# A change to a kernel

A Trainium2 kernel in raw Bass for eight cores. Each change is traced through the code before it is run; then its result is given, and at the end why.

## The inputs

From the reference program:

~~~python
D_MODEL = 1024
BATCH = 1
SEQ = 1024
DEPTH = 1
MIX_WIDTH = D_MODEL
ATTN_WIDTH = MIX_WIDTH // 2
POOL_WIDTH = MIX_WIDTH - ATTN_WIDTH
N_DIFF_HEADS = 4
DIFF_HEAD_DIM = ATTN_WIDTH // N_DIFF_HEADS // 2
DIFF_V_DIM = 2 * DIFF_HEAD_DIM
POOL_WINDOWS = (2, 4, 8, 16)
N_POOL_GROUPS = len(POOL_WINDOWS)
POOL_GROUP_DIM = POOL_WIDTH // N_POOL_GROUPS
IN_WIDTH = 3 * ATTN_WIDTH + POOL_WIDTH
FF_MULTIPLE = 256
D_FF = ((8 * D_MODEL + 3 * FF_MULTIPLE - 1) // (3 * FF_MULTIPLE)) * FF_MULTIPLE
Q_BLOCK = 128
NORM_EPS = 1e-5
kernel_name = "hymba_diffattn_multiscale_pool_block"
_drawn_inputs = setup_inputs
def setup_inputs(seed: int = 0) -> dict:
    key = jax.random.key(seed)
    ks = jax.random.split(key, 14)
    f32 = jnp.float32
    def nrm(k, shape, fan_in):
        return jax.random.normal(k, shape, f32) * (fan_in ** -0.5)
    def gain(k, shape):
        return 1.0 + 0.02 * jax.random.normal(k, shape, f32)
    return {
        "x": jax.random.normal(ks[0], (BATCH, SEQ, D_MODEL), f32),
        "norm1_g": gain(ks[1], (DEPTH, D_MODEL)),
        "w_in": nrm(ks[2], (DEPTH, D_MODEL, IN_WIDTH), D_MODEL),
        "lam_qk": 0.1 * jax.random.normal(ks[3], (DEPTH, 4, DIFF_HEAD_DIM), f32),
        "subln_g": gain(ks[4], (DEPTH, DIFF_V_DIM)),
        "pool_w": nrm(ks[5], (DEPTH, N_POOL_GROUPS, POOL_GROUP_DIM, POOL_GROUP_DIM), POOL_GROUP_DIM),
        "pool_scale": gain(ks[6], (DEPTH, POOL_WIDTH)),
        "w_out": nrm(ks[7], (DEPTH, MIX_WIDTH, D_MODEL), MIX_WIDTH),
        "norm2_g": gain(ks[8], (DEPTH, D_MODEL)),
        "w_gate": nrm(ks[9], (DEPTH, D_MODEL, D_FF), D_MODEL),
        "w_up": nrm(ks[10], (DEPTH, D_MODEL, D_FF), D_MODEL),
        "w_down": nrm(ks[11], (DEPTH, D_FF, D_MODEL), D_FF),
        "final_g": gain(ks[12], (D_MODEL,)),
    }
def setup_inputs(seed=0):
    import zlib
    import numpy as np
    out = dict(_drawn_inputs(seed))
    spreads = {}
    factors = {'lam_qk': 8.0, 'subln_g': 5.884, 'pool_scale': 5.288, 'norm2_g': 5.004, 'final_g': 2.894}
    for name, (base, spread) in spreads.items():
        noise = np.random.default_rng([zlib.crc32(name.encode()), seed]).standard_normal(out[name].shape)
        drawn = base * np.exp(spread * noise) if base else spread * noise
        out[name] = __import__('jax').numpy.asarray(drawn.astype(out[name].dtype))
    for name, factor in factors.items():
        out[name] = (out[name] * factor).astype(out[name].dtype)
    return out
~~~

## The kernel

This version passes the check below. Parts that the changes do not touch are left out, as marked.

~~~python
import math
from contextlib import ExitStack
import numpy as np
import concourse.bass as bass
from concourse import mybir
F32 = mybir.dt.float32
F32R = mybir.dt.float32r
ALU = mybir.AluOpType
ACT = mybir.ActivationFunctionType
CORES = 8
P = 128
BANK = 512
KIB = 1024
SEQ = D = 1024
HD = 64
H = G = 4
FF = 2816
NT = SEQ // P
KD = D // P
HALF = SEQ // 2
ATTN = H * P
POOL_WINDOWS = (2, 4, 8, 16)
NORM_EPS = 1e-5
LAMBDA_INIT = 0.8 - 0.6 * math.exp(-0.3 * 0)
SCALE = HD ** -0.5
# ... lines 26 to 28 left out
RUNS = 4
RUN = P // RUNS
STRETCH = SEQ // RUNS
HALO = max(POOL_WINDOWS)
SEEN = HALO + RUN
OWN = RUNS * SEEN
OTILE = OWN // 2
SPLIT = 6
FC = 256
NCH = FF // FC
FB = FC // P
GU_SLOTS, DN_SLOTS, DN_HIGH = 5, 4, 3
def hybrid_block(nc, x_all, x_cols, x_own, x_res, w_q, w_k01, w_k23, w_v, w_u, w_out, w_gu, w_dn, g1_col, g2, gf, lam,
                 subln_col, pool_w, pscale_col, q_pos, k_pos, inv_count, out):
    with ExitStack() as ctx:
        def sem(name):
            return ctx.enter_context(nc.semaphore(name))
        def at(name, offset, shape, dt=F32):
            return nc.alloc_sbuf_tensor_at(name, [P, *shape], dt, offset=offset)
        RA = 2 * KIB
        RB = RA + 64 * KIB
        RC = RB + 64 * KIB
        RD = RC + 32 * KIB
        RE = RD + 28 * KIB
        RF = RE + 16 * KIB
        xT_raw = at("xT_raw", RA, [KD, SEQ])
        xT_lo = at("xT_lo", RA, [KD, SEQ], F32R)
        xT_hi = at("xT_hi", RA + 32 * KIB, [KD, SEQ], F32R)
# ... lines 57 to 59 left out
        uT = [at(f"uT{b}", RA + 56 * KIB + b * 1536, [2, OWN]) for b in range(2)]
# ... lines 61 to 65 left out
        hTo = at("hTo", RB + 56 * KIB, [KD, OWN])
# ... lines 67 to 69 left out
        wk01_high = at("wk01_high", RC + 8 * KIB, [KD, 2 * P], F32R)
        wk23_raw = [at(f"wk{h}_raw", RC + 16 * KIB + (h - 2) * 8 * KIB, [KD, P]) for h in (2, 3)]
        wk23_low = [at(f"wk{h}_low", RC + 16 * KIB + (h - 2) * 8 * KIB, [KD, P], F32R) for h in (2, 3)]
        wk23_high = [at(f"wk{h}_high", RC + 20 * KIB + (h - 2) * 8 * KIB, [KD, P], F32R) for h in (2, 3)]
        prob = at("prob", RC, [2, 2, SEQ])
        zT = at("zT", RC + 16 * KIB, [KD, H * P])
        silu_g = at("silu_g", RC + 16 * KIB, [2, FC])
        gated = at("gated", RC + 18 * KIB, [2, FC])
        act_hi = at("act_hi", RC + 20 * KIB, [2, FC], F32R)
        act_lo = at("act_lo", RC + 22 * KIB, [2, FC], F32R)
        a_n = at("a_n", RC + 28 * KIB, [H, P])
        sq_junk = [at("sq_junk0", RD, [D]), at("sq_junk1", RD + 8 * KIB, [D])]
        kpos = at("kpos", RD + 4 * KIB, [SEQ])
        xo_junk_v = at("xo_junk_v", RD + 12 * KIB, [D])
        xo = at("xo", RD + 16 * KIB, [2, D])
        xo_junk = at("xo_junk", RD + 24 * KIB, [D])
        attT_hi = at("attT_hi", RD, [SPLIT, H, P], F32R)
# ... lines 87 to 96 stand in the diff
        h2n = at("h2n", RE, [D])
        h2T_hi = at("h2T_hi", RE + 4 * KIB, [KD, P], F32R)
        h2T_lo = at("h2T_lo", RE + 8 * KIB, [KD, P], F32R)
        y_out = at("y_out", RE + 12 * KIB, [D])
        mask = at("mask", RF, [SEQ])
# ... lines 102 to 109 stand in the diff
        ident = at("ident", RF + 14 * KIB, [P])
        small = [RF + 14 * KIB + 512]
        def tiny(name, n):
            offset, small[0] = small[0], small[0] + 32 * -(-n // 8)
            return at(name, offset, [n])
        g1c, pscale, sub_gain = tiny("g1c", KD), tiny("pscale", G), tiny("sub_gain", 2)
        qpos, mhalf = tiny("qpos", 2), tiny("mhalf", NT)
        lam_sum, lam_exp, neg_lam = tiny("lam_sum", 2), tiny("lam_exp", 2), tiny("neg_lam", 2)
        ss_o, ms_o, rs_o = tiny("ss_o", 2), tiny("ms_o", 2), tiny("rs_o", 2)
        ss_x, ms_x, rs_x = tiny("ss_x", NT), tiny("ms_x", NT), tiny("rs_x", NT)
        smax, nbias, lsum = tiny("smax", 2 * H), tiny("nbias", 2 * H), tiny("lsum", 2 * H)
        eps_l, rl2, l1_lam, cc = tiny("eps_l", H), tiny("rl2", H), tiny("l1_lam", H), tiny("cc", H)
        ss_a, ms_a, sc_a = tiny("ss_a", H), tiny("ms_a", H), tiny("sc_a", H)
        ss_2, ms_2, rs_2 = tiny("ss_2", 2), tiny("ms_2", 2), tiny("rs_2", 2)
        ss_3, ms_3, rs_3 = tiny("ss_3", 3), tiny("ms_3", 3), tiny("rs_3", 2)
        lam_at = -(-small[0] // KIB) * KIB
# ... lines 126 to 133 stand in the diff
        dn_raw = [at(f"dn_raw{i}", o, [FB, D]) for i, o in enumerate(dn_at)]
        dn_low = [at(f"dn_low{i}", o, [FB, D], F32R) for i, o in enumerate(dn_at)]
        gu_high = [at(f"gu_high{i}", o, [KD, 2 * FC], F32R) for i, o in enumerate(gu_hi_at)]
        dn_high = [at(f"dn_high{i}", o, [FB, D], F32R) for i, o in enumerate(dn_hi_at)]
# ... lines 138 to 146 stand in the diff
            return 2 * h + half + 1
        def rooted(t):
            return 1 if t < 4 else 2 if t < 6 else 3
        WO_PARTS = (slice(4, 6), slice(0, 2), slice(2, 4), slice(6, 8))
        LAST_PARTS = (slice(0, HALF), slice(HALF, HALF + 256), slice(HALF + 256, D))
        def out_cols(cols):
            return PS[:, cols.start // BANK, cols.start % BANK:(cols.stop - 1) % BANK + 1]
        def runs(ap):
            return ap.rearrange("p (r n) -> p r n", r=RUNS)
        def u_cols(g):
            return slice(HALO - POOL_WINDOWS[g], SEEN)
        xo_here = [sem(f"xo_here{i}") for i in range(2)]
# ... lines 159 to 165 stand in the diff
        wo_here = [sem(f"wo_here{i}") for i in range(4)]
        gu_here = [[sem(f"gu_here{s}_{i}") for i in range(2)] for s in range(GU_SLOTS)]
        dn_here = [sem(f"dn_here{s}") for s in range(DN_SLOTS)]
        ident_set, mhalf_set, poolc, dvec = sem("ident_set"), sem("mhalf_set"), sem("poolc"), sem("dvec")
        sq_o, sq_o_v, pow_o, xon_ready, xo_mm, hto_a, hto_v = (
# ... lines 171 to 180 stand in the diff
        t_mm, t_hi, t_lo = sem("t_mm"), sem("t_hi"), sem("t_lo")
        z_mm, z_even, z_odd, a_mm = sem("z_mm"), sem("z_even"), sem("z_odd"), sem("a_mm")
        sq_a, sq_a_v, ms_a_ready, pow_a, an_ready, at_mm, at_hi, at_lo = (
            sem("sq_a"), sem("sq_a_v"), sem("ms_a_ready"), sem("pow_a"), sem("an_ready"), sem("at_mm"), sem("at_hi"), sem("at_lo"))
        wo_hi, wo_lo, o_mm = sem("wo_hi"), sem("wo_lo"), sem("o_mm")
        x2_ready, sq_2, pow_2, h2_ready = sem("x2_ready"), sem("sq_2"), sem("pow_2"), sem("h2_ready")
        h2_mm, h2_hi, h2_lo = sem("h2_mm"), sem("h2_hi"), sem("h2_lo")
        gu_hi, gu_lo, dn_hi, dn_lo = sem("gu_hi"), sem("gu_lo"), sem("dn_hi"), sem("dn_lo")
        gu_mm, silu_done, gated_ready, ft_mm, act_hi_ready, act_lo_ready = (
            sem("gu_mm"), sem("silu_done"), sem("gated_ready"), sem("ft_mm"), sem("act_hi_ready"), sem("act_lo_ready"))
        d_mm, y_sum, y_gain, sq_3, pow_3, out_done = (
            sem("d_mm"), sem("y_sum"), sem("y_gain"), sem("sq_3"), sem("pow_3"), sem("out_done"))
        y_ready = [sem(f"y_ready{i}") for i in range(2)]
        def halves(i):
            return slice(i * HALF, (i + 1) * HALF)
        def block_cols(i):
            return slice(i * P, (i + 1) * P)
# ... lines 198 to 201 left out
        def _(sp):
            def load_xt(n):
                k, cols = xt_part(n)
                sp.dma_start(xT_raw[:, k, cols], x_cols[k, :, cols]).then_inc(xt_here[n], 16)
            def load_wk01(i):
                ks = slice(2 * i, 2 * i + 2)
                sp.dma_start(wk01_raw[:, ks, :], w_k01[:, ks, :]).then_inc(wk_here[i], 16)
            def load_wk23(h):
# ... lines 210 to 215 stand in the diff
            load_xt(1)
            load_xt(2)
# ... lines 218 to 247 stand in the diff
                    sp.wait_ge(gu_mm, c - GU_SLOTS + 1)
                for i in range(2):
                    ks = slice(4 * i, 4 * i + 4)
                    sp.dma_start(gu_raw[c % GU_SLOTS][:, ks, :], w_gu[c, :, ks, :]).then_inc(gu_here[c % GU_SLOTS][i], 16)
            def load_dn(c):
                if c >= DN_SLOTS:
                    sp.wait_ge(d_mm, c - DN_SLOTS + 1)
                sp.dma_start(dn_raw[c % DN_SLOTS][:, :, :], w_dn[c]).then_inc(dn_here[c % DN_SLOTS], 16)
            sp.wait_ge(s_read, 2 * H)
# ... lines 257 to 266 stand in the diff
            for c in range(2, NCH):
                if c + 1 < NCH:
                    load_gu(c + 1)
                load_dn(c)
                if c == 2:
                    sp.wait_ge(h2_ready, 2)
                    sp.dma_start(gf_row[:, :], gf.to_broadcast([P, D])).then_inc(gf_here, 16)
            for i in range(2):
                sp.wait_ge(y_ready[i], 1)
                sp.dma_start(out[:, halves(i)], y_out[:, halves(i)]).then_inc(out_done, 16)
            sp.wait_ge(out_done, 32)
        @block.gpsimd
        def _(gp):
# ... lines 280 to 292 left out
            rows = slice(0, OTILE)
# ... lines 294 to 311 left out
        def _(act):
# ... lines 313 to 317 left out
            def high_wk23(h):
                act.wait_ge(wk_here[2 + h], 16)
                nc.scalar.copy(wk23_high[h - 2][:, :, :], wk23_raw[h - 2][:, :, :]).then_inc(wk_hi, 1)
            def high_xt(n):
                k, cols = xt_part(n)
                act.wait_ge(xt_here[n], 16)
                nc.scalar.activation(xT_hi[:, k, cols], xT_raw[:, k, cols], ACT.Copy, scale=g1c[:, k:k + 1]).then_inc(xt_hi, 1)
            def square_x(t):
                act.wait_ge(x_here[t], 16)
                if t >= 2:
                    act.wait_ge(sq_x, t - 1)
                nc.scalar.activation(sq_junk[t % 2][:, :], xn[:, t, :], ACT.Square, accum_out=ss_x[:, t:t + 1]).then_inc(sq_x, 1)
            def high_h(t):
                act.wait_ge(pow_x, rooted(t))
# ... lines 332 to 341 stand in the diff
                    act.wait_ge(nb_ready, i + 1)
                    nc.scalar.activation(prob[:, h % 2, r, :], prob[:, h % 2, r, :], ACT.Exp, bias=nbias[:, i:i + 1],
                                         scale=SCALE, accum_out=lsum[:, i:i + 1]).then_inc(exp_done, 1)
            def high_t(h):
                if h == 0:
                    act.wait_ge(s_mm, 2)
                for b in range(2):
                    act.wait_ge(t_mm, 2 * h + b + 1)
                    blocks = bank(T_BANK + b).rearrange("p (n c) -> p n c", c=P)
                    n = min(SPLIT - 4 * b, 4)
# ... lines 352 to 363 stand in the diff
                for g in range(G):
                    nc.scalar.activation(mix_hi[:, H + g, :], bank(Y_BANK)[:, block_cols(g)], ACT.Copy,
                                         scale=pscale[:, g:g + 1]).then_inc(y_hi, 1)
            act.wait_ge(g1_here, 16)
            high_wk01(0)
            high_xt(0)
            high_xt(1)
            high_xt(2)
# ... lines 372 to 423 stand in the diff
                if i == 3:
                    act.wait_ge(y_mm, 1)
                nc.scalar.copy(wo_high[:, WO_PARTS[i], :], wo_raw[:, WO_PARTS[i], :]).then_inc(wo_hi, 1)
            def high_gu(c, i):
                ks = slice(4 * i, 4 * i + 4)
# ... lines 429 to 433 left out
                nc.scalar.copy(gu_high[c % 2][:, ks, :], gu_raw[c % GU_SLOTS][:, ks, :]).then_inc(gu_hi, 1)
# ... lines 435 to 452 left out
            for h in range(2):
                nc.scalar.activation(a_n[:, h, :], bank(A_BANK + h)[:, 0:P], ACT.Square,
                                     accum_out=ss_a[:, h:h + 1]).then_inc(sq_a, 1)
            high_gu(0, 1)
            act.wait_ge(at_mm, 1)
            nc.scalar.activation(mix_hi[:, 0:H, :], bank(AT_BANK).rearrange("p (h c) -> p h c", c=P), ACT.Copy,
                                 scale=sub_gain[:, 0:1]).then_inc(at_hi, 1)
# ... lines 460 to 496 left out
            for i, cols in enumerate(LAST_PARTS):
                act.wait_ge(y_sum, i + 1)
                nc.scalar.activation(h2n[:, cols], x2[:, cols], ACT.Square, scale=D ** -0.5,
                                     accum_out=ss_3[:, i:i + 1]).then_inc(sq_3, 1)
# ... lines 501 to 504 left out
        def _(ve):
# ... lines 506 to 515 left out
            def low_wk23(h):
                ve.wait_ge(wk_hi, 3 + h)
                nc.vector.tensor_tensor(wk23_low[h - 2][:, :, :], wk23_raw[h - 2][:, :, :],
                                        wk23_high[h - 2][:, :, :].bitcast(F32), ALU.subtract).then_inc(wk_lo, 1)
            def low_xt(n):
                k, cols = xt_part(n)
                ve.wait_ge(xt_hi, n + 1)
                nc.vector.scalar_tensor_tensor(out=xT_lo[:, k, cols], in0=xT_raw[:, k, cols], scalar=g1c[:, k:k + 1],
                                               in1=xT_hi[:, k, cols].bitcast(F32), op0=ALU.mult,
                                               op1=ALU.subtract).then_inc(xt_lo, 1)
            def low_h(t):
                ve.wait_ge(hn_hi, t + 1)
                nc.vector.scalar_tensor_tensor(out=xn_lo[:, t, :], in0=xn[:, t, :], scalar=rs_x[:, t:t + 1],
                                               in1=xn_hi[:, t, :].bitcast(F32), op0=ALU.mult,
                                               op1=ALU.subtract).then_inc(hn_lo, 1)
            def late_h(t):
# ... lines 532 to 545 stand in the diff
                first = HALO - w + 2
                ve.wait_ge(u_ready, g + 1)
                link(nc.vector.tensor_tensor(win[0][:, :, first:SEEN], u[:, :, first:SEEN], u[:, :, first - 1:SEEN - 1], ALU.add))
                a, reach = 0, 2
                while reach < w:
                    first += reach
                    link(nc.vector.tensor_tensor(win[1 - a][:, :, first:SEEN], win[a][:, :, first:SEEN],
# ... lines 553 to 556 left out
                nc.vector.tensor_tensor(runs(resid[:, g, :]), mean, u[:, :, HALO:SEEN], ALU.subtract).then_inc(res_ready, 1)
                ve.wait_ge(res_ready, g + 1)
            def mask_max(h):
                ve.wait_ge(s_mm, h + 1)
                if h >= 2:
                    ve.wait_ge(t_mm, 2 * (h - 1))
                for r in range(2):
                    i = 2 * h + r
                    nc.vector.tensor_tensor_reduce(
                        out=prob[:, h % 2, r, :],
                        in0=PS[:, S_BANK + 2 * r:S_BANK + 2 * r + 2, :].rearrange("p b n -> p (b n)"),
                        in1=mask[:, :], scale=1.0, scalar=LOWEST, op0=ALU.add, op1=ALU.max,
                        accum_out=smax[:, i:i + 1]).then_inc(s_read, 1)
                    ve.wait_ge(s_read, i + 1)
                    nc.vector.tensor_scalar(nbias[:, i:i + 1], smax[:, i:i + 1], -SCALE, None, ALU.mult).then_inc(nb_ready, 1)
            def combine(h):
                ve.wait_ge(exp_done, 2 * h + 1)
                link(nc.vector.tensor_scalar(l1_lam[:, h:h + 1], lsum[:, 2 * h:2 * h + 1], neg_lam[:, 0:1], None, ALU.mult))
                ve.wait_ge(exp_done, 2 * h + 2)
                link(nc.vector.reciprocal(rl2[:, h:h + 1], lsum[:, 2 * h + 1:2 * h + 2]))
                link(nc.vector.tensor_tensor(cc[:, h:h + 1], rl2[:, h:h + 1], l1_lam[:, h:h + 1], ALU.mult))
                for b in range(2):
                    nc.vector.scalar_tensor_tensor(out=prob[:, h % 2, 0, halves(b)], in0=prob[:, h % 2, 1, halves(b)],
                                                   scalar=cc[:, h:h + 1], in1=prob[:, h % 2, 0, halves(b)], op0=ALU.mult,
                                                   op1=ALU.add).then_inc(att_ready, 1)
            def low_t(h):
                for b in range(2):
                    n = min(SPLIT - 4 * b, 4)
                    ve.wait_ge(t_hi, 3 * h + (3 if b else 1))
                    blocks = bank(T_BANK + b).rearrange("p (n c) -> p n c", c=P)[:, 0:n, :]
                    nc.vector.tensor_tensor(attT_lo[:, 4 * b:4 * b + n, h, :], blocks,
                                            attT_hi[:, 4 * b:4 * b + n, h, :].bitcast(F32), ALU.subtract).then_inc(t_lo, 1)
            low_wk01(0)
            low_xt(0)
            low_xt(1)
            low_xt(2)
# ... lines 593 to 665 stand in the diff
            ve.wait_ge(inv_here, 16)
            pooling(0)
            pooling(1)
            def low_wo(i):
                ve.wait_ge(wo_hi, i + 1)
                nc.vector.tensor_tensor(wo_low[:, WO_PARTS[i], :], wo_raw[:, WO_PARTS[i], :],
                                        wo_high[:, WO_PARTS[i], :].bitcast(F32), ALU.subtract).then_inc(wo_lo, 1)
# ... lines 673 to 694 left out
            for h in range(2, H):
                nc.vector.tensor_tensor_reduce(out=h2n[:, block_cols(h)], in0=a_n[:, h, :], in1=a_n[:, h, :],
                                               scale=1.0, scalar=0.0, op0=ALU.mult, op1=ALU.add,
                                               accum_out=ss_a[:, h:h + 1]).then_inc(sq_a_v, 1)
# ... lines 699 to 773 left out
        def _(pe):
            def three(dst, a_hi, a_lo, b_hi, b_lo, start, stop):
                nc.tensor.matmul(dst, a_hi, b_hi, start=start, stop=False)
                nc.tensor.matmul(dst, a_hi, b_lo, start=False, stop=False)
                return nc.tensor.matmul(dst, a_lo, b_hi, start=False, stop=stop)
            def two_halves(banks, a_hi, a_lo, b_hi, b_lo, start, stop):
                for a, b, first, last in ((a_hi, b_hi, start, False), (a_hi, b_lo, False, False), (a_lo, b_hi, False, stop)):
                    mm = [nc.tensor.matmul(bank(banks + i), a, b[:, halves(i)], start=first, stop=last) for i in range(2)]
# ... lines 782 to 785 left out
            def transpose_own():
                pe.wait_ge(xon_ready, 2)
                for b in range(4):
                    for i in range(2):
                        for a in range(2):
                            c0 = i * OWN + a * OTILE
                            tr = nc.tensor.transpose(bank(XO_BANK + b)[:, c0:c0 + OTILE], xo[0:OTILE, a, block_cols(2 * b + i)],
                                                     ident[0:OTILE, 0:OTILE])
                    tr.then_inc(xo_mm, 1)
            def first_keys():
                four = [(h, half) for h in range(2) for half in range(2)]
                for half in range(2):
                    pe.wait_ge(wk_hi, 1)
                    pe.wait_ge(xt_hi, half + 1)
# ... lines 800 to 802 left out
                pe.wait_ge(wk_lo, 1)
                for h, half in four:
                    nc.tensor.matmul(bank(K_BANK[h, half]), wk01_low[:, 0, block_cols(h)], xT_hi[:, 0, halves(half)],
                                     start=False, stop=False)
                pe.wait_ge(xt_lo, 2)
                for h, half in four:
# ... lines 809 to 814 stand in the diff
                        mm = three(bank(K_BANK[h, half]), wk01_high[:, k, block_cols(h)], wk01_low[:, k, block_cols(h)],
# ... lines 816 to 863 stand in the diff
                    for i in range(4):
# ... lines 865 to 879 stand in the diff
                pe.wait_ge(pool_here, 32)
                for g in range(G):
                    mm = nc.tensor.matmul(bank(Y_BANK)[:, block_cols(g)], pw[:, g, :], resid[:, g, :], start=True, stop=True)
                mm.then_inc(y_mm, 1)
# ... lines 884 to 911 stand in the diff
            def att_h(d):
                dst = bank(d % 2).rearrange("p (h q) -> p h q", h=H)
                for kb in range(NT):
                    if d == 0:
                        if kb % 4 == 0:
                            pe.wait_ge(t_lo, 2 * (H - 1) + kb // 4 + 1)
                        if kb < SPLIT:
                            pe.wait_ge(hn_lo, kb + 1)
                        else:
                            pe.wait_ge(hn_late, kb - SPLIT + 1)
# ... lines 922 to 926 left out
                    else:
                        mm = nc.tensor.matmul(dst[:, :, q0:P], xn[:, kb, ds], attT_late[:, kb - SPLIT, :, q0:P],
                                              start=False, stop=kb == NT - 1)
                mm.then_inc(z_mm, 1)
            def values(d):
                z_copied(d)
                for h in range(H):
                    mm = nc.tensor.matmul(bank(A_BANK + h)[:, 0:P], zT[:, d, block_cols(h)], wv[:, d, block_cols(h)],
# ... lines 935 to 1053 left out
    rows = lay(x)[0]
# ... lines 1055 to 1101 left out
~~~

## The check

Each version is built for the chip and then run in the instruction-level simulator with its race detector on. The run must end, and the outputs must be finite and agree with the reference within bounds. A version can fail by a data race, a semaphore race, a deadlock, NaN or inf, wrong values, a read of memory that it has not written, or a refusal by the build. The simulator fills memory that was never written with NaN and refuses most reads of bytes that still belong to an earlier tile.

## Change 1, to the kernel above

~~~diff
--- before.py
+++ after.py
@@ -87,10 +87,8 @@
         attT_late = at("attT_late", RD + 12 * KIB, [NT - SPLIT, H, P])
         attT_lo = at("attT_lo", RD + 16 * KIB, [SPLIT, H, P], F32R)
         x2 = at("x2", RD + 24 * KIB, [D])
-        k_at = [RD, RD + 8 * KIB, RC + 16 * KIB, RC + 24 * KIB]
-        kT_f = [at(f"kT_f{h}", o, [SEQ]) for h, o in enumerate(k_at)]
-        kT_lo = [at(f"kT_lo{h}", o, [SEQ], F32R) for h, o in enumerate(k_at)]
-        kT_hi = [at(f"kT_hi{h}", o + 4 * KIB, [SEQ], F32R) for h, o in enumerate(k_at)]
+        k_at = [RD, RD + 4 * KIB, RC + 16 * KIB, RC + 20 * KIB]
+        kT = [at(f"kT{h}", o, [SEQ]) for h, o in enumerate(k_at)]
         wq = at("wq", RE, [H, KD, P])
         wu = [at(f"wu{g}", RE + g * 4 * KIB, [KD, P]) for g in range(G)]
         wv = at("wv", RE, [KD, ATTN])
@@ -102,8 +100,7 @@
         g2_row = at("g2_row", RF, [D])
         gf_row = at("gf_row", RF, [D])
         rs_row = at("rs_row", RF + 4 * KIB, [SEQ])
-        qT_hi = at("qT_hi", RF + 8 * KIB, [H, P], F32R)
-        qT_lo = at("qT_lo", RF + 10 * KIB, [H, P], F32R)
+        qT = at("qT", RF + 8 * KIB, [H, P])
         mix_hi = at("mix_hi", RF + 4 * KIB, [KD, P], F32R)
         mix_lo = at("mix_lo", RF + 8 * KIB, [KD, P], F32R)
         inv_cnt = at("inv_cnt", RF + 12 * KIB, [G, P])
@@ -126,8 +123,8 @@
         lam_in = at("lam_in", lam_at, [4, HD])
         lam_pr = at("lam_pr", lam_at + KIB, [2, HD])
         gu_at = [RC, RB, RB + 16 * KIB, RA, RA + 16 * KIB]
-        dn_at = [RD, RD + 8 * KIB, RA + 32 * KIB, RA + 40 * KIB]
-        gu_hi_at = [RB + 32 * KIB, RB + 48 * KIB]
+        dn_at = [RB + 56 * KIB, RB + 48 * KIB, RA + 32 * KIB, RA + 40 * KIB]
+        gu_hi_at = [RB + 32 * KIB, RD]
         dn_hi_at = [RD + 16 * KIB, RA + 48 * KIB, RA + 56 * KIB]
         gu_raw = [at(f"gu_raw{i}", o, [KD, 2 * FC]) for i, o in enumerate(gu_at)]
         gu_low = [at(f"gu_low{i}", o, [KD, 2 * FC], F32R) for i, o in enumerate(gu_at)]
@@ -138,9 +135,9 @@
         PS = ctx.enter_context(nc.psum_tensor("PS", [P, 8, BANK], F32))
         def bank(b):
             return PS[:, b, :]
-        K_BANK = {(0, 0): 0, (0, 1): 1, (1, 0): 2, (1, 1): 3, (2, 0): 7, (2, 1): 4, (3, 0): 7, (3, 1): 4}
-        XO_BANK, Q_BANK, RS_BANK, S_BANK, T_BANK = 4, 4, 5, 0, 5
-        U_BANK = (7, 4)
+        K_BANK = {(0, 0): 0, (0, 1): 1, (1, 0): 2, (1, 1): 3, (2, 0): 4, (2, 1): 5, (3, 0): 4, (3, 1): 5}
+        XO_BANK, Q_BANK, S_BANK, T_BANK = 4, 6, 0, 6
+        RS_BANK, U_BANK = (7, 5), (4, 5)
         Y_BANK, AT_BANK, A_BANK, H2_BANK, GU_BANK, FT_BANK = 7, 6, 2, 6, 2, 4
         WARM_BANK = 7
         def k_done(h, half):
@@ -159,7 +156,7 @@
         x_here = [sem(f"x_here{t}") for t in range(NT)]
         xt_here = [sem(f"xt_here{n}") for n in range(KD + 1)]
         g1_here, consts_here, pool_here, inv_here = sem("g1_here"), sem("consts_here"), sem("pool_here"), sem("inv_here")
-        wq_here = [sem(f"wq_here{i}") for i in range(2)]
+        wq_here = [sem(f"wq_here{h}") for h in range(H)]
         wu_here = [sem(f"wu_here{g}") for g in range(G)]
         wk_here = [sem(f"wk_here{i}") for i in range(6)]
         wv_here, x2_here, g2_here, gf_here = sem("wv_here"), sem("x2_here"), sem("g2_here"), sem("gf_here")
@@ -171,10 +168,9 @@
             sem("sq_o"), sem("sq_o_v"), sem("pow_o"), sem("xon_ready"), sem("xo_mm"), sem("hto_a"), sem("hto_v"))
         sq_x, pow_x, rs_mm, rs_row_ready = sem("sq_x"), sem("pow_x"), sem("rs_mm"), sem("rs_row_ready")
         xt_hi, xt_lo, hn_hi, hn_lo, hn_late = sem("xt_hi"), sem("xt_lo"), sem("hn_hi"), sem("hn_lo"), sem("hn_late")
-        q_mm, qt_hi, qt_lo, u_mm, u_ready = sem("q_mm"), sem("qt_hi"), sem("qt_lo"), sem("u_mm"), sem("u_ready")
+        q_mm, qt_ready, u_mm, u_ready = sem("q_mm"), sem("qt_ready"), sem("u_mm"), sem("u_ready")
         lam_ready, lam_a, mask_ready = sem("lam_ready"), sem("lam_a"), sem("mask_ready")
-        wk_hi, wk_lo, k_mm, kt_f, kt_hi, kt_lo = (
-            sem("wk_hi"), sem("wk_lo"), sem("k_mm"), sem("kt_f"), sem("kt_hi"), sem("kt_lo"))
+        wk_hi, wk_lo, k_mm, kt_ready = sem("wk_hi"), sem("wk_lo"), sem("k_mm"), sem("kt_ready")
         s_mm, s_read, nb_ready, exp_done, att_ready = (
             sem("s_mm"), sem("s_read"), sem("nb_ready"), sem("exp_done"), sem("att_ready"))
         res_ready, y_mm, y_hi, y_lo = sem("res_ready"), sem("y_mm"), sem("y_hi"), sem("y_lo")
@@ -210,6 +206,8 @@
                 sp.dma_start(wk23_raw[h - 2][:, :, :], w_k23[h - 2]).then_inc(wk_here[2 + h], 16)
             def load_x(t):
                 sp.dma_start(xn[:, t, :], x_all[t * P:(t + 1) * P, :]).then_inc(x_here[t], 16)
+            def load_wq(h):
+                sp.dma_start(wq[:, h, :, :], w_q[:, h, :, :]).then_inc(wq_here[h], 16)
             sp.dma_start(g1c[:, :], g1_col).then_inc(g1_here, 16)
             load_wk01(0)
             load_xt(0)
@@ -218,30 +216,31 @@
             for i in range(1, 4):
                 load_wk01(i)
                 load_xt(2 * i + 1)
-                if i == 3:
-                    for j in range(2):
-                        sp.dma_start(xo[0:OTILE, j, :], x_own[j * OTILE:(j + 1) * OTILE, :]).then_inc(xo_here[j], 16)
                 load_xt(2 * i + 2)
-            for i in range(2):
-                sp.dma_start(wq[:, 2 * i:2 * i + 2, :, :], w_q[:, 2 * i:2 * i + 2, :, :]).then_inc(wq_here[i], 16)
+            for j in range(2):
+                sp.dma_start(xo[0:OTILE, j, :], x_own[j * OTILE:(j + 1) * OTILE, :]).then_inc(xo_here[j], 16)
             load_wk23(2)
             for t in range(NT):
                 load_x(t)
-            load_wk23(3)
+            load_wq(0)
+            sp.dma_start(kpos[:, :], k_pos.to_broadcast([P, SEQ])).then_inc(consts_here, 16)
+            sp.dma_start(qpos[:, 0:1], q_pos).then_inc(consts_here, 16)
             sp.dma_start(lam_in[:, :, :], lam.to_broadcast([P, 4, HD])).then_inc(consts_here, 16)
             sp.dma_start(sub_gain[:, 1:2], subln_col).then_inc(consts_here, 16)
-            sp.dma_start(qpos[:, 0:1], q_pos).then_inc(consts_here, 16)
-            sp.dma_start(kpos[:, :], k_pos.to_broadcast([P, SEQ])).then_inc(consts_here, 16)
+            load_wq(1)
+            load_wk23(3)
+            load_wq(2)
+            load_wq(3)
             sp.dma_start(inv_cnt[:, :, :], inv_count.to_broadcast([P, G, P])).then_inc(inv_here, 16)
             sp.dma_start(pscale[:, :], pscale_col).then_inc(pool_here, 16)
             sp.dma_start(pw[:, :, :], pool_w).then_inc(pool_here, 16)
-            sp.wait_ge(q_mm, 1)
             for g in range(G):
+                sp.wait_ge(q_mm, g + 1)
                 sp.dma_start(wu[g][:, :, :], w_u[:, g, :, :]).then_inc(wu_here[g], 16)
             sp.wait_ge(k_mm, 2 * H)
             for i in range(4):
                 sp.dma_start(wo_raw[:, WO_PARTS[i], :], w_out[:, WO_PARTS[i], :]).then_inc(wo_here[i], 16)
-            sp.wait_ge(u_mm, 2)
+            sp.wait_ge(u_mm, G)
             sp.dma_start(wv[:, :, :], w_v).then_inc(wv_here, 16)
             def load_gu(c):
                 if c >= GU_SLOTS:
@@ -257,10 +256,11 @@
             sp.dma_start(g2_row[:, :], g2.to_broadcast([P, D])).then_inc(g2_here, 16)
             sp.wait_ge(t_mm, 2 * H)
             load_gu(0)
+            sp.wait_ge(y_mm, 1)
+            load_dn(0)
             sp.wait_ge(z_mm, KD)
             sp.dma_start(x2[:, :], x_res).then_inc(x2_here, 16)
             load_gu(1)
-            load_dn(0)
             load_gu(2)
             load_dn(1)
             sp.wait_ge(o_mm, 2)
@@ -332,10 +332,10 @@
                 nc.scalar.activation(xn_hi[:, t, :], xn[:, t, :], ACT.Copy, scale=rs_x[:, t:t + 1]).then_inc(hn_hi, 1)
             def copy_rs(i):
                 act.wait_ge(rs_mm, i + 1)
-                nc.scalar.copy(rs_row[:, halves(i)], bank(RS_BANK + i)).then_inc(rs_row_ready, 1)
-            def high_kt(h, half):
-                act.wait_ge(kt_f, k_done(h, half))
-                nc.scalar.copy(kT_hi[h][:, halves(half)], kT_f[h][:, halves(half)]).then_inc(kt_hi, 1)
+                nc.scalar.copy(rs_row[:, halves(i)], bank(RS_BANK[i])).then_inc(rs_row_ready, 1)
+            def copy_q(h):
+                act.wait_ge(q_mm, h + 1)
+                nc.scalar.copy(qT[:, h, :], bank(Q_BANK)[:, block_cols(h)]).then_inc(qt_ready, 1)
             def exps(h):
                 for r in range(2):
                     i = 2 * h + r
@@ -352,12 +352,12 @@
                     nc.scalar.copy(attT_hi[:, 4 * b:4 * b + n, h, :], blocks[:, 0:n, :]).then_inc(t_hi, 1)
                     if n < 4:
                         nc.scalar.copy(attT_late[:, :, h, :], blocks[:, n:4, :]).then_inc(t_hi, 1)
-            def copy_u(b):
-                act.wait_ge(u_mm, b + 1)
-                for i in range(2):
-                    seen = u_cols(2 * b + i)
-                    nc.scalar.copy(runs(uT[b][:, i, :])[:, :, seen],
-                                   runs(bank(U_BANK[b])[:, i * OWN:(i + 1) * OWN])[:, :, seen]).then_inc(u_ready, 1)
+            def copy_u(g):
+                act.wait_ge(u_mm, g + 1)
+                b, i = divmod(g, 2)
+                seen = u_cols(g)
+                nc.scalar.copy(runs(uT[b][:, i, :])[:, :, seen],
+                               runs(bank(U_BANK[b])[:, i * OWN:(i + 1) * OWN])[:, :, seen]).then_inc(u_ready, 1)
             def high_y():
                 act.wait_ge(y_mm, 1)
                 act.wait_ge(pool_here, 32)
@@ -372,52 +372,47 @@
             for i in range(1, 4):
                 high_wk01(i)
                 high_xt(2 * i + 1)
-                if i == 3:
-                    act.wait_ge(xo_here[0], 16)
-                    nc.scalar.activation(xo_junk[0:OTILE, :], xo[0:OTILE, 0, :], ACT.Square,
-                                         accum_out=ss_o[0:OTILE, 0:1]).then_inc(sq_o, 1)
                 high_xt(2 * i + 2)
+            act.wait_ge(xo_here[0], 16)
+            nc.scalar.activation(xo_junk[0:OTILE, :], xo[0:OTILE, 0, :], ACT.Square,
+                                 accum_out=ss_o[0:OTILE, 0:1]).then_inc(sq_o, 1)
+            high_wk23(2)
+            for t in range(4):
+                square_x(t)
             for b in range(2):
                 act.wait_ge(xo_mm, b + 1)
                 for i in range(2):
                     k = 2 * b + i
                     nc.scalar.activation(hTo[:, k, :], bank(XO_BANK + b)[:, i * OWN:(i + 1) * OWN], ACT.Copy,
                                          scale=g1c[:, k:k + 1]).then_inc(hto_a, 1)
-            high_wk23(2)
-            for t in range(6):
+            for t in range(4, NT):
                 square_x(t)
-            act.wait_ge(q_mm, 1)
-            nc.scalar.copy(qT_hi[:, :, :], bank(Q_BANK).rearrange("p (h c) -> p h c", c=P)).then_inc(qt_hi, 1)
-            square_x(6)
             high_h(0)
-            square_x(7)
-            high_h(1)
             copy_rs(0)
             copy_rs(1)
-            high_kt(0, 0)
-            high_kt(0, 1)
-            high_wk23(3)
-            high_kt(1, 0)
-            high_kt(1, 1)
+            copy_q(0)
+            high_h(1)
             act.wait_ge(lam_ready, 1)
             nc.scalar.activation(lam_exp[:, :], lam_sum[:, :], ACT.Exp).then_inc(lam_a, 1)
+            copy_q(1)
+            exps(0)
+            high_wk23(3)
             high_h(2)
-            exps(0)
-            high_kt(2, 0)
-            high_kt(2, 1)
+            exps(1)
+            copy_q(2)
+            copy_q(3)
             high_h(3)
             high_t(0)
-            exps(1)
             high_h(4)
-            high_kt(3, 0)
-            high_kt(3, 1)
             exps(2)
+            high_h(5)
             high_t(1)
-            high_h(5)
             copy_u(0)
             exps(3)
+            copy_u(1)
+            copy_u(2)
             high_t(2)
-            copy_u(1)
+            copy_u(3)
             high_t(3)
             def high_wo(i):
                 act.wait_ge(wo_here[i], 16)
@@ -532,14 +527,10 @@
                 ve.wait_ge(pow_x, rooted(t))
                 nc.vector.tensor_scalar(xn[:, t, :], xn[:, t, :], rs_x[:, t:t + 1], None, ALU.mult).then_inc(hn_late, 1)
             def scaled_kt(h, half):
-                ve.wait_ge(k_mm, k_done(h, half if h < 2 else 1))
+                ve.wait_ge(k_mm, k_done(h, half))
                 ve.wait_ge(rs_row_ready, half + 1)
-                nc.vector.tensor_tensor(kT_f[h][:, halves(half)], bank(K_BANK[h, half]), rs_row[:, halves(half)],
-                                        ALU.mult).then_inc(kt_f, 1)
-            def low_kt(h, half):
-                ve.wait_ge(kt_hi, k_done(h, half))
-                nc.vector.tensor_tensor(kT_lo[h][:, halves(half)], kT_f[h][:, halves(half)],
-                                        kT_hi[h][:, halves(half)].bitcast(F32), ALU.subtract).then_inc(kt_lo, 1)
+                nc.vector.tensor_tensor(kT[h][:, halves(half)], bank(K_BANK[h, half]), rs_row[:, halves(half)],
+                                        ALU.mult).then_inc(kt_ready, 1)
             def pooling(g):
                 w = POOL_WINDOWS[g]
                 u = runs(uT[g // 2][:, g % 2, :])
@@ -593,73 +584,61 @@
             for i in range(1, 4):
                 low_wk01(i)
                 low_xt(2 * i + 1)
-                if i == 3:
-                    ve.wait_ge(xo_here[1], 16)
-                    nc.vector.tensor_tensor_reduce(out=xo_junk_v[0:OTILE, :], in0=xo[0:OTILE, 1, :], in1=xo[0:OTILE, 1, :],
-                                                   scale=1.0, scalar=0.0, op0=ALU.mult, op1=ALU.add,
-                                                   accum_out=ss_o[0:OTILE, 1:2]).then_inc(sq_o_v, 1)
                 low_xt(2 * i + 2)
+            ve.wait_ge(xo_here[1], 16)
+            nc.vector.tensor_tensor_reduce(out=xo_junk_v[0:OTILE, :], in0=xo[0:OTILE, 1, :], in1=xo[0:OTILE, 1, :],
+                                           scale=1.0, scalar=0.0, op0=ALU.mult, op1=ALU.add,
+                                           accum_out=ss_o[0:OTILE, 1:2]).then_inc(sq_o_v, 1)
             ve.wait_ge(pow_o, 1)
             for i in range(2):
                 nc.vector.tensor_scalar(xo[0:OTILE, i, :], xo[0:OTILE, i, :], rs_o[0:OTILE, i:i + 1], None,
                                         ALU.mult).then_inc(xon_ready, 1)
+            low_wk23(2)
             for b in range(2, 4):
                 ve.wait_ge(xo_mm, b + 1)
                 for i in range(2):
                     k = 2 * b + i
                     nc.vector.tensor_scalar(hTo[:, k, :], bank(XO_BANK + b)[:, i * OWN:(i + 1) * OWN], g1c[:, k:k + 1], None,
                                             ALU.mult).then_inc(hto_v, 1)
-            low_wk23(2)
-            ve.wait_ge(qt_hi, 1)
-            nc.vector.tensor_tensor(qT_lo[:, :, :], bank(Q_BANK).rearrange("p (h c) -> p h c", c=P),
-                                    qT_hi[:, :, :].bitcast(F32), ALU.subtract).then_inc(qt_lo, 1)
+            for t in range(SPLIT, NT):
+                late_h(t)
+            low_h(0)
+            scaled_kt(0, 0)
+            scaled_kt(0, 1)
             ve.wait_ge(consts_here, 16 * 4)
             nc.vector.tensor_scalar(mask[:, :], kpos[:, :], qpos[:, 0:1], MASKED, ALU.is_gt, ALU.mult).then_inc(mask_ready, 1)
-            low_h(0)
-            low_h(1)
-            for t in range(SPLIT, NT):
-                late_h(t)
-            ve.wait_ge(mask_ready, 1)
-            scaled_kt(0, 0)
-            scaled_kt(0, 1)
-            low_kt(0, 0)
-            scaled_kt(1, 0)
-            low_kt(0, 1)
-            scaled_kt(1, 1)
-            low_wk23(3)
-            low_kt(1, 0)
-            low_kt(1, 1)
-            scaled_kt(2, 0)
-            scaled_kt(2, 1)
             for r in range(2):
                 link(nc.vector.tensor_tensor(lam_pr[:, r, :], lam_in[:, 2 * r, :], lam_in[:, 2 * r + 1, :], ALU.mult))
                 link(nc.vector.reduce_sum(lam_sum[:, r:r + 1], lam_pr[:, r, :], mybir.AxisListType.X))
             nc.vector.tensor_scalar(sub_gain[:, 0:1], sub_gain[:, 1:2], 1.0 - LAMBDA_INIT, None, ALU.mult).then_inc(lam_ready, 1)
             ve.wait_ge(lam_ready, 1)
+            ve.wait_ge(mask_ready, 1)
             mask_max(0)
+            scaled_kt(1, 0)
+            scaled_kt(1, 1)
             ve.wait_ge(lam_a, 1)
             link(nc.vector.tensor_scalar(neg_lam[:, 1:2], lam_exp[:, 1:2], -LAMBDA_INIT, None, ALU.add))
             link(nc.vector.tensor_tensor(neg_lam[:, 0:1], neg_lam[:, 1:2], lam_exp[:, 0:1], ALU.subtract))
+            low_h(1)
+            combine(0)
+            low_wk23(3)
+            scaled_kt(2, 0)
+            scaled_kt(2, 1)
+            mask_max(1)
             low_h(2)
-            low_kt(2, 0)
-            combine(0)
-            low_kt(2, 1)
-            mask_max(1)
+            combine(1)
+            low_t(0)
             low_h(3)
-            low_t(0)
-            combine(1)
             scaled_kt(3, 0)
+            mask_max(2)
+            low_h(4)
+            combine(2)
             scaled_kt(3, 1)
-            mask_max(2)
-            low_kt(3, 0)
-            low_kt(3, 1)
-            low_h(4)
             low_t(1)
-            combine(2)
+            mask_max(3)
             low_h(5)
-            mask_max(3)
+            combine(3)
             low_t(2)
-            combine(3)
             low_t(3)
             l1 = lsum[:, :].rearrange("p (h r) -> p h r", r=2)[:, :, 0]
             nc.vector.scalar_tensor_tensor(out=eps_l[:, :], in0=l1, scalar=NORM_EPS, in1=l1, op0=ALU.mult, op1=ALU.mult)
@@ -809,6 +788,8 @@
                     nc.tensor.matmul(bank(K_BANK[h, half]), wk01_high[:, 0, block_cols(h)], xT_lo[:, 0, halves(half)],
                                      start=False, stop=False)
                 for k in range(1, KD):
+                    if k == KD - 1:
+                        transpose_own()
                     pe.wait_ge(wk_lo, k // 2 + 1)
                     pe.wait_ge(xt_lo, k + 2)
                     for h, half in four:
@@ -816,48 +797,41 @@
                                    xT_hi[:, k, halves(half)], xT_lo[:, k, halves(half)], False, k == KD - 1)
                         if k == KD - 1:
                             mm.then_inc(k_mm, 1)
-                    if k == 5:
-                        transpose_own()
-            def keys(h, half):
-                dst = bank(K_BANK[h, half])
+            def keys(h, half, first=0, last=KD):
                 pe.wait_ge(wk_lo, 3 + h)
+                for k in range(first, last):
+                    mm = three(bank(K_BANK[h, half]), wk23_high[h - 2][:, k, :], wk23_low[h - 2][:, k, :],
+                               xT_hi[:, k, halves(half)], xT_lo[:, k, halves(half)], k == 0, k == KD - 1)
+                if last == KD:
+                    mm.then_inc(k_mm, 1)
+            def queries(h):
+                pe.wait_ge(wq_here[h], 16)
                 for k in range(KD):
-                    mm = three(dst, wk23_high[h - 2][:, k, :], wk23_low[h - 2][:, k, :], xT_hi[:, k, halves(half)],
-                               xT_lo[:, k, halves(half)], k == 0, k == KD - 1)
-                mm.then_inc(k_mm, 1)
-            def queries():
-                pe.wait_ge(hto_a, 4)
-                pe.wait_ge(hto_v, 4)
-                for h in range(H):
-                    pe.wait_ge(wq_here[h // 2], 16)
-                    for k in range(KD):
-                        mm = nc.tensor.matmul(bank(Q_BANK)[:, block_cols(h)], wq[:, h, k, :], runs(hTo[:, k, :])[:, :, HALO:SEEN],
-                                              start=k == 0, stop=k == KD - 1)
+                    mm = nc.tensor.matmul(bank(Q_BANK)[:, block_cols(h)], wq[:, h, k, :], runs(hTo[:, k, :])[:, :, HALO:SEEN],
+                                          start=k == 0, stop=k == KD - 1)
                 mm.then_inc(q_mm, 1)
             def spread_roots(i):
                 pe.wait_ge(pow_x, rooted(4 * i + 3))
                 for j in range(4):
                     t = 4 * i + j
-                    tr = nc.tensor.transpose(bank(RS_BANK + i)[:, block_cols(j)], rs_x[:, t:t + 1].to_broadcast([P, P]), ident[:, :])
+                    tr = nc.tensor.transpose(bank(RS_BANK[i])[:, block_cols(j)], rs_x[:, t:t + 1].to_broadcast([P, P]), ident[:, :])
                 tr.then_inc(rs_mm, 1)
             def scores(h):
-                pe.wait_ge(kt_f, 4)
-                pe.wait_ge(qt_lo, 1)
+                pe.wait_ge(qt_ready, h + 1)
                 if h > 0:
                     pe.wait_ge(s_read, 2 * h)
                 for half in range(2):
-                    pe.wait_ge(kt_lo, 2 * h + half + 1)
-                    for a, b, first, last in ((qT_hi, kT_hi[h], True, False), (qT_hi, kT_lo[h], False, False),
-                                              (qT_lo, kT_hi[h], False, True)):
-                        for r in range(2):
-                            rows = slice(r * HD, (r + 1) * HD)
-                            mm = nc.tensor.matmul(bank(S_BANK + 2 * r + half), a[rows, h, :], b[rows, halves(half)],
-                                                  start=first, stop=last)
+                    pe.wait_ge(kt_ready, 4 if h == 0 and half == 0 else k_done(h, half))
+                    for r in range(2):
+                        rows = slice(r * HD, (r + 1) * HD)
+                        mm = nc.tensor.matmul(bank(S_BANK + 2 * r + half), qT[rows, h, :], kT[h][rows, halves(half)],
+                                              start=True, stop=True)
                 mm.then_inc(s_mm, 1)
             def transpose_att(h):
                 for b in range(2):
                     pe.wait_ge(att_ready, 2 * h + b + 1)
                     if h == 0:
+                        pe.wait_ge(qt_ready, H)
                         pe.wait_ge(rs_row_ready, 2)
                     else:
                         pe.wait_ge(t_lo, 2 * (h - 1) + b + 1)
@@ -865,15 +839,14 @@
                         tr = nc.tensor.transpose(bank(T_BANK + b)[:, block_cols(i)], prob[:, h % 2, 0, block_cols(4 * b + i)],
                                                  ident[:, :])
                     tr.then_inc(t_mm, 1)
-            def pool_in(b):
-                for i in range(2):
-                    g = 2 * b + i
-                    seen = u_cols(g)
-                    pe.wait_ge(wu_here[g], 16)
-                    dst = runs(bank(U_BANK[b])[:, i * OWN:(i + 1) * OWN])[:, :, seen]
-                    for k in range(KD):
-                        mm = nc.tensor.matmul(dst, wu[g][:, k, :], runs(hTo[:, k, :])[:, :, seen],
-                                              start=k == 0, stop=k == KD - 1)
+            def pool_in(g):
+                b, i = divmod(g, 2)
+                seen = u_cols(g)
+                pe.wait_ge(wu_here[g], 16)
+                dst = runs(bank(U_BANK[b])[:, i * OWN:(i + 1) * OWN])[:, :, seen]
+                for k in range(KD):
+                    mm = nc.tensor.matmul(dst, wu[g][:, k, :], runs(hTo[:, k, :])[:, :, seen],
+                                          start=k == 0, stop=k == KD - 1)
                 mm.then_inc(u_mm, 1)
             def pool_out():
                 pe.wait_ge(res_ready, G)
@@ -884,28 +857,35 @@
             pe.wait_ge(ident_set, 1)
             keep_warm(16)
             first_keys()
-            queries()
+            pe.wait_ge(hto_a, 2)
+            keys(2, 0)
             pe.wait_ge(hto_v, 4)
-            keys(2, 0)
             spread_roots(0)
+            pe.wait_ge(hto_a, 4)
             spread_roots(1)
-            pe.wait_ge(qt_lo, 1)
-            keys(2, 1)
+            queries(0)
+            pe.wait_ge(rs_row_ready, 2)
+            keys(2, 1, 0, 2)
             scores(0)
-            pe.wait_ge(kt_f, k_done(2, 0))
-            keys(3, 0)
+            queries(1)
+            keys(2, 1, 2)
             scores(1)
+            queries(2)
+            queries(3)
+            pe.wait_ge(kt_ready, k_done(2, 0))
+            keys(3, 0, 0, 2)
             transpose_att(0)
-            pe.wait_ge(kt_f, k_done(2, 1))
+            keys(3, 0, 2)
+            scores(2)
             keys(3, 1)
-            scores(2)
             transpose_att(1)
-            pe.wait_ge(kt_f, k_done(3, 0))
+            pe.wait_ge(kt_ready, k_done(3, 0))
             pool_in(0)
             scores(3)
+            pool_in(1)
+            pool_in(2)
             transpose_att(2)
-            pe.wait_ge(kt_f, k_done(3, 1))
-            pool_in(1)
+            pool_in(3)
             transpose_att(3)
             def z_copied(d):
                 pe.wait_ge(z_odd if d % 2 else z_even, d // 2 + 1)
~~~

### Trace

1. Hunks in order.
- SBUF map: the kT_f/kT_lo/kT_hi triples become one `kT[h]`, 4 KiB each, at RD, RD+4K, RC+16K, RC+20K. `qT_hi`/`qT_lo` become `qT` at RF+8K. `dn_at` and `gu_hi_at` move.
- PSUM map: K banks for heads 2 and 3 become 4 and 5; Q 6, T 6 and 7, RS (7, 5), U (4, 5).
- Semaphores: four `wq_here`; `qt_ready` and `kt_ready` replace the hi/lo chains.
- SP: per-head wq loads, xo after the xT parts, wu[g] behind `q_mm` g+1, wv behind `u_mm` 4, `load_dn(0)` behind `y_mm`.
- ACT: `copy_q(h)`, per-group `copy_u(g)`, new order.
- VectorE: `scaled_kt` waits on its own half and writes kT; `low_kt` is gone; new order.
- PE: `transpose_own` before k=7, partial `keys`, per-head `queries`, plain fp32 `scores`, new order.

2. kT overlays. kT[0] covers RD to RD+4K, where `sq_junk0` lies. Do squares still run when `scaled_kt(0,0)` writes? It waits for `rs_row_ready` 1, given by ACT's `copy_rs(0)`. That copy needs `rs_mm` 1, and `spread_roots(0)` needs `pow_x` of `rooted(3)`. The even squares t=4 and t=6 precede `copy_rs(0)` on ACT's strict FIFO queue, whose completion reaches VectorE through that increment. Closed by `ve.wait_ge(rs_row_ready, half + 1)` and ACT's order. Its writer, `scaled_kt(1,*)`, stands after `ve.wait_ge(mask_ready, 1)`, so the read of kpos is over.

3. PSUM in the early phase.
- XO uses banks 4 to 7. `keys(2, 0)` writes bank 4 after `hto_a` 2, and bank 4 is drained by the first two ACT copies.
- `spread_roots(0)` writes bank 7 after `hto_v` 4, and `spread_roots(1)` writes bank 5 after `hto_a` 4.
- `queries(0)` writes bank 6, drained by VectorE and covered by `hto_v` 4.
- `keys(2, 1, 0, 2)` writes bank 5 after `rs_row_ready` 2, so both root copies are out.

Every early bank has its wait.

4. Early cycle check around `transpose_own`. PE at k=7 waits for `xon_ready` 2. VectorE gives it after `pow_o`, which follows the two xo squares. Before those, VectorE runs `low_xt(8)` on `xt_hi` 9, and ACT runs `high_xt(8)` before its xo square; neither needs a PE result of k=7. ACT's wait for `xo_mm` 1 comes after `high_wk23(2)` and four squares, none of which needs PE. The gpsimd lines giving `pow_o` and `pow_x` are left out. No cycle shows here.

5. The first scores. PE's program is `queries(0)`, then `rs_row_ready` 2, `keys(2, 1, 0, 2)`, `scores(0)`.
- In `scores(0)`, `pe.wait_ge(qt_ready, 1)` is met by `copy_q(0)`, which follows `queries(0)`.
- For half 0 the next wait is `pe.wait_ge(kt_ready, 4 if h == 0 and half == 0 else k_done(h, half))`, so `kt_ready` must be 4.
- The value 4 has a reason: S banks 0 to 3 include banks 2 and 3, the K banks of head 1, which must be drained before scores overwrite them.

Who raises `kt_ready`? Only `scaled_kt`, by 1 a call. So four calls, (0,0), (0,1), (1,0) and (1,1), must complete first.

6. VectorE's order against that count. After the late_h loop the printed order is `low_h(0)`, `scaled_kt(0, 0)`, `scaled_kt(0, 1)`, the mask, the lam products, `lam_ready`, `mask_ready`, then `mask_max(0)`, then `scaled_kt(1, 0)` and `scaled_kt(1, 1)`.
- At `mask_max(0)`, `kt_ready` is 2.
- The first line of `mask_max` is `ve.wait_ge(s_mm, h + 1)`, so it waits for `s_mm` 1.
- `s_mm` is raised only by `mm.then_inc(s_mm, 1)` at the end of `scores(h)`, and the first such call is `scores(0)`.

Can any other instruction break this? No earlier `scores` exists in PE's program, and the engines' waits are met in program order on their own queues. PE stands at `kt_ready` 4 holding 2, and VectorE stands at `s_mm` 1 holding 0. The two remaining `scaled_kt` calls lie behind VectorE's wait, and the scores matmuls lie behind PE's. This is a two-engine cycle on every schedule.

7. Do the other engines reach anything that frees it? ACT has done `copy_q(0)`, `high_h(1)` and the lam exponent, and then waits in `copy_q(1)` for `q_mm` 2, which `queries(1)` gives after `scores(0)`. SP waits at `sp.wait_ge(q_mm, 2)` for wu[1]. Neither raises `kt_ready` or `s_mm`. The removed order had all four head-0 and head-1 `scaled_kt` calls before `mask_max(0)`, so the count 4 was reachable there.

8. Places beyond the stop, briefly.
- `scaled_kt(2, 0)` now waits for `k_mm` 5 instead of 6 and writes kT[2] columns 0 to 511, the 2 KiB from RC+16K. `wk23_low[0]` k 0 to 3 lies there. `keys(2, 1, 2)` reads k=2 and 3 of it. The latest PE result that VectorE knows of by then is `queries(1)`, through `copy_q(1)` before `exps(0)`, and `keys(2, 1, 2)` comes after that on PE. Nothing printed orders the write after those reads, so this is an unordered overlap.
- `queries(2)` is followed at once by `queries(3)`, which writes bank 6 while `copy_q(2)` may read bank 6 after `q_mm` 3. The Trainium skill's PSUM page says two engines on the same bank and quadrant at once raise `PSUM_COLLISION`, even at disjoint columns.
- kT[3] over `wk23_high[0]` is sound: `scaled_kt(3, 0)` waits for `k_mm` 7, after both passes of head 2.

Both faults lie behind the wait of step 6 and are never reached.

9. Is there anything earlier than the stop? wu[0] replaces wq head 0 at RE after `q_mm` 1, equal 4 KiB spans, so that is ordered. The fp32 operands of `scores`, qT and kT at rows 0 and 64, share start partitions and are legal for TensorE. The step 2 overlays hold.

10. Weighing. The cycle between `scores(0)` (needs `kt_ready` 4) and `mask_max(0)` (needs `s_mm` 1, placed before two of the four increments) is certain on every schedule. The overlap in RC+16K and the bank 6 conflict would come later and cannot be met before it. The forecast is that the run stops with PE and VectorE waiting on each other.

Verdict before the run: it deadlocks (chance of passing: 2 in 100).

### Result

The version deadlocked.

~~~text
DeadlockException: Deadlock detected!
simulate(): machine quiescent with 60 timeline(s) still parked — deadlock:
  core 0 I-1296: parked on SemWait { wait: SyncWait { sync_type: semaphore, id: 189, ant_name: Some("kt_ready"), wait_mode: sem_ge_imm, wait_value: Some(4), wait_reg: None }, receive_overhead_ns: 29 }
  core 0 I-212: parked on SemWait { wait: SyncWait { sync_type: semaphore, id: 179, ant_name: Some("q_mm"), wait_mode: sem_ge_imm, wait_value: Some(2), wait_reg: None }, receive_overhead_ns: 0 }
[cut]
~~~

## Trying a fix

Step 6 found it: I-1296 is PE in `scores(0)`, parked on `kt_ready` 4; I-212 is SP's `q_mm` 2 of step 7. Head 1's `scaled_kt` calls must precede `mask_max(0)`, yet follow `mask_ready`, because kT[1] overlays kpos. Step 8's slips, and their likeness in `pool_in`, need waits.

~~~diff
--- before.py
+++ after.py
@@ -528,5 +528,5 @@
                 nc.vector.tensor_scalar(xn[:, t, :], xn[:, t, :], rs_x[:, t:t + 1], None, ALU.mult).then_inc(hn_late, 1)
             def scaled_kt(h, half):
-                ve.wait_ge(k_mm, k_done(h, half))
+                ve.wait_ge(k_mm, k_done(h, 1 if h == 2 else half))
                 ve.wait_ge(rs_row_ready, half + 1)
                 nc.vector.tensor_tensor(kT[h][:, halves(half)], bank(K_BANK[h, half]), rs_row[:, halves(half)],
@@ -614,7 +614,7 @@
             ve.wait_ge(lam_ready, 1)
             ve.wait_ge(mask_ready, 1)
-            mask_max(0)
             scaled_kt(1, 0)
             scaled_kt(1, 1)
+            mask_max(0)
             ve.wait_ge(lam_a, 1)
             link(nc.vector.tensor_scalar(neg_lam[:, 1:2], lam_exp[:, 1:2], -LAMBDA_INIT, None, ALU.add))
@@ -807,4 +807,6 @@
             def queries(h):
                 pe.wait_ge(wq_here[h], 16)
+                if h > 0:
+                    pe.wait_ge(qt_ready, h)
                 for k in range(KD):
                     mm = nc.tensor.matmul(bank(Q_BANK)[:, block_cols(h)], wq[:, h, k, :], runs(hTo[:, k, :])[:, :, HALO:SEEN],
@@ -844,4 +846,6 @@
                 seen = u_cols(g)
                 pe.wait_ge(wu_here[g], 16)
+                if i > 0:
+                    pe.wait_ge(u_ready, g)
                 dst = runs(bank(U_BANK[b])[:, i * OWN:(i + 1) * OWN])[:, :, seen]
                 for k in range(KD):
~~~

`kt_ready` reaches 4 before VectorE asks for `s_mm` 1. Head 2's write now follows `k_mm` 6, which PE gives before `scores(1)` and without further VectorE work. `queries(3)` follows `copy_q(2)`; `pool_in(1)` and `pool_in(3)` follow `copy_u(0)` and `copy_u(2)`, each of which ACT reaches from earlier PE results. No new cycle shows. The remaining risk is an overlay with tiles whose lines are left out, such as the moved `dn_at` and `gu_hi_at` slots. Chance of passing: 82 in 100.

The patched version passed the check.

The run confirms that the cycle is gone; it does not test the other hunks alone, nor was the patched version run on a chip. The patch cures the fault. The cause says "I-212 is SP's", but ACT's `copy_q(1)` also waits for `q_mm` 2 and the line names no engine. Given up: `scaled_kt(2, 0)` waits for both halves, and `queries(3)` for `copy_q(2)` behind `exps(1)`. The new waits in `queries(1)` and `queries(2)` repeat order that `scores` already gives.

## Why change 1 failed

The deciding rule comes from the code: each engine meets its waits in its own program order. The Trainium skill's architecture page gives each engine its own instruction stream, synchronised through semaphores, so a chip would hang too (not run). Before the change, all four `scaled_kt` calls of heads 0 and 1 stood after the wait for `mask_ready` and before `mask_max(0)`.

The trace in hindsight. The forecast was right. Steps 5 and 6 decided it.

The printed lines show the wait for `kt_ready` 4 and one of the two `q_mm` 2 waits of step 7; VectorE's wait for `s_mm` 1 is not among them and follows from the code. Both faults of step 8 follow from the code, but the failing run did not reach them. The patched version orders both: `scaled_kt` for head 2 waits for `k_mm` 6, and `queries(3)` waits for `qt_ready` 3.

The trace overlooked further conflicts of the bank 6 kind: `pool_in(1)` could write bank 4 while `copy_u(0)` reads it, and `pool_in(3)` bank 5 while `copy_u(2)` reads it. The patched version adds `u_ready` waits there. No run met these faults. Step 4 left the gpsimd lines open, and the message does not point there.

To carry over. When producer calls are moved past a consumer on one engine, count the increments still issued before that engine's next wait, and compare with the count the other engine needs before it can satisfy that wait.
